# A change to a kernel

A Trainium2 kernel in Tile. Each change is traced through the code before it is run; then its result is given, and at the end why.

## The inputs

From the reference program:

~~~python
D_MODEL = 1024
BATCH = 1
SEQ = 256
DEPTH = 2
D_FF = 2752
HEAD_DIM = 64
HEAD_SLOTS = 16
NUM_BUCKETS = 32
T5_MAX_EXACT = 16
T5_MAX_DIST = 128
Q_BLOCK = 128
GATHER_Q_BLOCK = 32
RMS_EPS = 1e-6
NEG_INF = -1e30
MLA_HEADS = 8
MLA_NOPE = 64
MLA_ROPE = 32
MLA_V = 64
MLA_Q_LORA = 256
MLA_KV_LORA = 128
ROPE_THETA = 10000.0
NSA_HEADS = 8
NSA_GROUPS = 2
NSA_HPG = NSA_HEADS // NSA_GROUPS
NSA_CMP_LEN = 32
NSA_CMP_STRIDE = 16
NSA_CMP_HID = 256
NSA_SLC_BLOCK = 64
NSA_SLC_TOP = 8
NSA_WINDOW = 512
NSA_FORCED = 1e6
DIL_PAIRS = ((128, 1), (512, 4), (2048, 16))
DIL_HPG = 4
DIL_SLOTS = len(DIL_PAIRS) * DIL_HPG
MOBA_HEADS = 4
MOBA_BLOCK = 256
MOBA_TOP = 3
EV_SPLITS = (MLA_Q_LORA, MLA_KV_LORA, MLA_ROPE, NSA_HEADS * HEAD_DIM) + (NSA_GROUPS * HEAD_DIM,) * 6 + (3 * NSA_HEADS,)
EV_COLS = sum(EV_SPLITS)
EV_OUT = MLA_HEADS * MLA_V + NSA_HEADS * HEAD_DIM
OD_SPLITS = (DIL_SLOTS * HEAD_DIM,) * 3 + (MOBA_HEADS * HEAD_DIM,) * 3
OD_COLS = sum(OD_SPLITS)
def setup_inputs(seed: int = 0) -> dict:
    key = jax.random.key(seed)
    keys = iter(jax.random.split(key, 32))
    def nrm(shape, scale):
        return jax.random.normal(next(keys), shape, jnp.float32) * scale
    return {
        'x': nrm((BATCH, SEQ, D_MODEL), 1.0),
        'c': nrm((BATCH, D_MODEL), 1.0),
        't5_bias': nrm((NUM_BUCKETS, HEAD_SLOTS), 0.5),
        'ada_w': nrm((DEPTH, D_MODEL, 9 * D_MODEL), D_MODEL ** -0.5),
        'ada_b': nrm((DEPTH, 9 * D_MODEL), 0.02),
        'norm_g': 1.0 + nrm((DEPTH, 3, D_MODEL), 0.05),
        'ffn_w_in': nrm((DEPTH, 2, D_MODEL, 2 * D_FF), D_MODEL ** -0.5),
        'ffn_w_out': nrm((DEPTH, 2, D_FF, D_MODEL), D_FF ** -0.5),
        'ev_w_in': nrm((N_EVEN, D_MODEL, EV_COLS), D_MODEL ** -0.5),
        'ev_w_out': nrm((N_EVEN, EV_OUT, D_MODEL), EV_OUT ** -0.5),
        'mla_q_norm_g': 1.0 + nrm((N_EVEN, MLA_Q_LORA), 0.05),
        'mla_kv_norm_g': 1.0 + nrm((N_EVEN, MLA_KV_LORA), 0.05),
        'mla_w_uq': nrm((N_EVEN, MLA_Q_LORA, MLA_HEADS * (MLA_NOPE + MLA_ROPE)), MLA_Q_LORA ** -0.5),
        'mla_w_ukv': nrm((N_EVEN, MLA_KV_LORA, MLA_HEADS * (MLA_NOPE + MLA_V)), MLA_KV_LORA ** -0.5),
        'mla_qk_g': 1.0 + nrm((N_EVEN, 2, MLA_NOPE + MLA_ROPE), 0.05),
        'nsa_cmp_pe': nrm((N_EVEN, 2, NSA_CMP_LEN, HEAD_DIM), 0.1),
        'nsa_cmp_w1': nrm((N_EVEN, 2, NSA_CMP_LEN * HEAD_DIM, NSA_CMP_HID), (NSA_CMP_LEN * HEAD_DIM) ** -0.5),
        'nsa_cmp_w2': nrm((N_EVEN, 2, NSA_CMP_HID, HEAD_DIM), NSA_CMP_HID ** -0.5),
        'nsa_qk_g': 1.0 + nrm((N_EVEN, 2, HEAD_DIM), 0.05),
        'od_w_in': nrm((N_ODD, D_MODEL, OD_COLS), D_MODEL ** -0.5),
        'od_w_out': nrm((N_ODD, OD_OUT, D_MODEL), OD_OUT ** -0.5),
        'dil_qk_g': 1.0 + nrm((N_ODD, 2, HEAD_DIM), 0.05),
        'moba_qk_g': 1.0 + nrm((N_ODD, 2, HEAD_DIM), 0.05),
    }
def setup_inputs(seed=0):
    import zlib
    import numpy as np
    out = dict(_drawn_inputs(seed))
    spreads = {}
    factors = {'mla_q_norm_g': 8.0,
     'mla_kv_norm_g': 4.141,
     'mla_qk_g': 8.0,
     'nsa_cmp_pe': 4.83,
     'nsa_qk_g': 8.0,
     'dil_qk_g': 8.0,
     'moba_qk_g': 8.0}
    for name, (base, spread) in spreads.items():
        noise = np.random.default_rng([zlib.crc32(name.encode()), seed]).standard_normal(out[name].shape)
        drawn = base * np.exp(spread * noise) if base else spread * noise
        out[name] = jnp.asarray(drawn.astype(out[name].dtype))
    for name, factor in factors.items():
        out[name] = (out[name] * factor).astype(out[name].dtype)
    return out
~~~

## The kernel

This version passes the check below. Parts that the changes do not touch are left out, as marked.

~~~python
import math
from contextlib import ExitStack
import numpy as np
import concourse.bass as bass
import concourse.tile as tile
from concourse import mybir
from concourse._compat import with_exitstack
F32 = mybir.dt.float32
I32 = mybir.dt.int32
F32R = mybir.dt.float32r
AF = mybir.ActivationFunctionType
OP = mybir.AluOpType
AX = mybir.AxisListType
S = 256
# ... lines 15 to 36 left out
):
    nc = tc.nc
    V, A, G, T = nc.vector, nc.scalar, nc.gpsimd, nc.tensor
# ... lines 40 to 42 left out
    slots = ctx.enter_context(tc.tile_pool(name="slots", bufs=NS))
    hl = ctx.enter_context(tc.tile_pool(name="hl", bufs=HLN))
    keep = ctx.enter_context(tc.tile_pool(name="keep", bufs=1))
    small = ctx.enter_context(tc.tile_pool(name="small", bufs=4))
    psum = ctx.enter_context(tc.tile_pool(name="psum", bufs=4, space=bass.MemoryType.PSUM))
    dram = ctx.enter_context(tc.tile_pool(name="dram", bufs=1, space=bass.MemoryType.DRAM))
    ctx.enter_context(tc.manual_schedule())
    def acc():
        return psum.tile([128, 512], F32, tag="acc", name="acc")
    def wps():
        return psum.tile([128, 512], F32, tag="w", name="wps")
    jobs, tiles, done_flags = [], {}, []
# ... lines 55 to 61 left out
    live = []
    def pump():
        while nxt[0] < len(jobs):
# ... lines 65 to 74 left out
            t = slots.tile([128, SLOT], F32, name="slot")
# ... lines 76 to 102 left out
    def settle():
        while owed:
# ... lines 105 to 121 left out
        h = pool.tile([128, width], F32R, tag="H", name="H")
# ... lines 123 to 136 left out
    def piece(i):
        settle()
        while len(ready) <= i:
# ... lines 140 to 142 left out
    def pop(n=1, ahead=True):
# ... lines 144 to 146 left out
        while ahead and prep():
# ... lines 148 to 191 left out
                  lambda v: v.rearrange("p (k s c) -> p k s c", k=2, s=2), 128, 4 * n,
                  (h == 1 or u == 10) and kk + 2 == nk)
    def o_piece(f, u, ft):
        rows = 64 if (u, ft) == (10, 1) else 128
        add_piece(("o", f, u), lambda t: t[0:rows, 1024 * ft:1024 * ft + 1024], ident_dst, rows, 1024, ft == 1)
    def ffn_stream(f, ada, first=None):
        ada = list(ada)
        n = len(ada)
        share = [0, 1, 3, 5, 7, 8, 8] if first else [n * c // 5 for c in range(6)] + [n]
        phase[0] = f
        for c in range(6):
            for kh in range(4 if c < 5 else 2):
                if c == 0 and kh == 2 and first:
                    first()
                ab_job(f, c, kh)
            if c:
                o_job(f, 2 * c - 1)
            o_job(f, 2 * c)
            if f == 0 and c == 2:
                add_job("bias", lambda: write_bias())
            for a in ada[share[c]:share[c + 1]]:
                ada_job(*a)
        for u in range(11):
            if u == 0 and first:
                for uu in range(2):
                    for kp in range(2):
                        u_piece(f, uu, kp)
                for uu in range(2):
                    for kp in range(2, 4):
                        u_piece(f, uu, kp)
            elif not (u == 1 and first):
                for kp in range(4):
                    u_piece(f, u, kp)
            if 0 < u < 9:
                for ft in range(2):
                    o_piece(f, u - 1, ft)
        for u in range(8, 11):
            for ft in range(2):
                o_piece(f, u, ft)
    def norm_ada(n):
        i, b = divmod(n, 3)
        return [(i, 6 * b + s) for s in (0, 2, 1, 3)]
    def gate_ada(n):
        i, b = divmod(n, 3)
        return [(i, 6 * b + s) for s in (4, 5)]
# ... lines 237 to 247 stand in the diff
        m = (800, 920)[h]
        phase[0] = ("ev", -1)[h]
        for kh in range(4):
            add_job(("evi", h, kh), [(
                lambda t, m=m, d=d, n=n: t[:, 0:2 * m].rearrange("p (k c) -> p k c", k=2)[:, :, d:d + n],
                AP(ev_w_in, kh * 256 * 1720 + c, [[1720, 128], [128 * 1720, 2], [1, n]])) for d, c, n in EVC[h]])
            for k in range(2):
                add_piece(("evi", h, kh), lambda t, k=k, m=m: t[:, m * k:m * k + m], ident_dst, 128, m, k == 1)
            if (h, kh) in EVA:
                ada_job(*ev_ada.pop(0))
    add_job(("uq",), [
        (lambda t: t[:, 0:1536].rearrange("p (k c) -> p k c", k=2),
         AP(mla_w_uq, 0, [[768, 128], [128 * 768, 2], [1, 768]]))])
    add_job(("ukv",), [(lambda t: t[:, 0:1024], AP(mla_w_ukv, 0, [[1024, 128], [1, 1024]]))])
    for kv in range(2):
        for z in range(2):
            add_job(("w1", kv, z), [(
                lambda t: t[:, 0:2048].rearrange("p (k c) -> p k c", k=8),
                AP(nsa_cmp_w1, kv * 2048 * 256 + z * 1024 * 256, [[256, 128], [128 * 256, 8], [1, 256]]))])
    for a in ev_ada:
        ada_job(*a)
    for j in range(4):
        add_job(("evo", j), [(
            lambda t: t[:, 0:2048].rearrange("p (k c) -> p k c", k=2),
            AP(ev_w_out, 256 * j * D, [[D, 128], [128 * D, 2], [1, D]]))] if j < 2 else [(
                lambda t, g=g: t[64 * g:64 * g + 64, 0:2048].rearrange("p (k c) -> p k c", k=2),
                AP(ev_w_out, (512 + 256 * g + 128 * (j - 2)) * D, [[D, 64], [64 * D, 2], [1, D]])) for g in range(2)])
        for k in range(2):
            add_piece(("evo", j), lambda t, k=k: t[:, 1024 * k:1024 * k + 1024], ident_dst, 128, 1024, k == 1)
    ffn_stream(1, plan_ada["f1"])
    ffn_stream(2, plan_ada["f2"])
    od_ada = list(plan_ada["od"])
    for q in range(6):
        phase[0] = "od" if q < 2 else -1
        for kh in range(2):
            add_job(("odi", q, kh), [(
                lambda t: t[:, 0:2048].rearrange("p (k c) -> p k c", k=4),
                AP(od_w_in, kh * 512 * 3072 + (0, 1, 2, 4, 5, 3)[q] * 512, [[3072, 128], [128 * 3072, 4], [1, 512]]))])
            if q in (1, 3) and kh == 0:
                ada_job(*od_ada.pop(0))
            for k in range(2):
                add_piece(("odi", q, kh), lambda t, k=k: t[:, 1024 * k:1024 * k + 1024], ident_dst, 128, 1024, k == 1)
    for a in od_ada:
        ada_job(*a)
# ... lines 292 to 297 left out
    ffn_stream(3, plan_ada["f3"])
# ... lines 299 to 369 left out
    def half_mean(v, m):
        V.tensor_scalar(v, v, 0.5 / m, 0.5 * EPS, op0=OP.mult, op1=OP.add)
    modS, modG, gates = {}, {}, {}
    def ada_steps(i, s, factor, eng):
        b, q = divmod(s, 6)
        n = 3 * i + b
        st = []
        first = n == 0 and q in (0, 2)
        def begin():
            st.append(small.tile([128, 512], F32, tag="ada", name="ada", bufs=3))
            if q >= 4:
                G.memset(st[0], 0.0)
                G.dma_start(st[0][0:1, :], AP(ada_b, i * 9 * D + s * 512, [[512, 1], [1, 512]]))
        def part(jh, js):
            if not st:
                begin()
            w = take(("ada", i, s, jh))[:, 0:2048].rearrange("p (j c) -> p j c", j=4)
            c4 = cact[:, 4 * jh:4 * jh + 4]
            a = st[0]
            if eng is V:
                for j in js:
                    if first and j == 3:
                        if jh == 0:
                            st.append(acc())
                        for c in range(4):
                            T.matmul(st[1][:, c:c + 1], lhsT=w[:, 3, 128 * c:128 * c + 128], rhs=c4[:, 3:4],
                                     start=jh == 0 and c == 0, stop=False, skip_group_check=True)
                    elif jh == 0 and j == 0 and q < 4:
                        V.tensor_scalar(a, w[:, j], c4[:, j:j + 1], None, op0=OP.mult)
                    else:
                        V.scalar_tensor_tensor(a, w[:, j], c4[:, j:j + 1], a, op0=OP.mult, op1=OP.add)
            else:
                G.tensor_tensor(w, w, c4[:, :, None].to_broadcast([128, 4, 512]), op=OP.mult)
                G.tensor_tensor(w[:, 0:2], w[:, 0:2], w[:, 2:4], op=OP.add)
                if jh == 0 and q < 4:
                    G.tensor_tensor(a, w[:, 0], w[:, 1], op=OP.add)
                else:
                    G.tensor_tensor(w[:, 0], w[:, 0], w[:, 1], op=OP.add)
                    G.tensor_tensor(a, a, w[:, 0], op=OP.add)
            if js[-1] == 3:
                done(("ada", i, s, jh))
        def finA():
            if q >= 4:
                st.extend(keep.tile([128, 512], F32R, tag="ytmp", name="ahl", bufs=2) for _ in range(2))
                A.activation(st[1], st[0], AF.Copy)
                owed.append(lambda: V.tensor_tensor(st[2], st[0], st[1].bitcast(F32), op=OP.subtract))
        def finB():
            settle()
            ps = st[1] if first else (acc if n == 0 and q < 4 else wps)()
            if q >= 4:
                if q == 4:
                    gates[n] = keep.tile([128, D], F32, tag="gate", name="gate", bufs=1)
                for z in range(2):
                    T.matmul(ps, lhsT=onesr, rhs=st[1 + z], start=z == 0, stop=z == 1)
                A.activation(gates[n][:, (q - 4) * 512:(q - 3) * 512], ps, AF.Copy, scale=factor)
                return
            for c in range(4):
                T.matmul(ps[:, c:c + 1], lhsT=st[0][:, 128 * c:128 * c + 128], rhs=ones,
                         start=c == 0 and not first, stop=c == 3, skip_group_check=True)
            bcol = vec[i][:, 4 * s:4 * s + 4]
            c0 = 4 * (q % 2)
            if q < 2:
                if n not in modS:
                    modS[n] = const.tile([128, 8], F32, name=f"modS{n}")
                V.tensor_tensor(modS[n][:, c0:c0 + 4], ps[:, 0:4], bcol, op=OP.add)
            else:
                if n not in modG:
                    modG[n] = const.tile([128, 8], F32, name=f"modG{n}")
                o = modG[n][:, c0:c0 + 4]
                V.scalar_tensor_tensor(o, ps[:, 0:4], 1.0, bcol, op0=OP.add, op1=OP.add)
                V.tensor_tensor(o, o, vec[2][:, 8 * n + c0:8 * n + c0 + 4], op=OP.mult)
        cut = ((0, 1), (2, 3)) if eng is V else ((0, 1, 2, 3),)
        return begin, [(("ada", i, s, jh), lambda jh=jh, js=js: part(jh, js)) for jh in range(2) for js in cut], finA, finB
    bgq, fins, tick = [], [], [0]
    TRE, TRF, TRO = 3, 4, 4
    SPL = (1, 0, 0)
    LB = nc.sync, nc.sync, nc.sync
    OF = (7, 8, 9, 10)
    TTJ = 5
    PRE = 1
    OG, FG, RG = 3, 4, 1
    C0, NT = 1, 3
# ... lines 452 to 458 stand in the diff
        steps = [(3 * i + s // 6, ada_steps(i, s, 1.0 if (3 * i + s // 6) % 3 == 1 else 0.5, eng)) for i, s in lst]
        for z, (_, (_, parts, fa, fb)) in enumerate(steps):
            nb_ = steps[z + 1][1][0] if z + 1 < len(steps) and lst[z + 1][1] % 6 >= 4 else None
            def last(p=parts[-1][1], fa=fa, fb=fb, nb_=nb_, fbt=FBG if lst[z][1] % 6 >= 4 else FB):
                p()
                if nb_:
                    nb_()
                fins.append((tick[0] + 2, fa))
                fins.append((tick[0] + fbt, fb))
            for nm, p in parts[:-1]:
                bgq.append((index[nm], p))
            bgq.append((index[parts[-1][0]], last))
        if steps and lst[0][1] % 6 >= 4:
            steps[0][1][0]()
    def due(force=False):
        while fins and (force or fins[0][0] <= tick[0]):
            fins.pop(0)[1]()
    def bg(n=2):
        tick[0] += 1
        due()
        lim = index[pieces[npre[0]][0]] if npre[0] < len(pieces) else len(jobs)
        while bgq and n > 0 and bgq[0][0] < min(lim, nxt[0]):
            n -= 1
            bgq.pop(0)[1]()
    def bg_next():
        if len(fins) > 1:
            due(True)
        bgq.pop(0)[1]()
    def bg_flush():
        while bgq:
            bg_next()
        due(True)
    def xtile():
        return keep.tile([128, 1152], F32, tag="xn", name="xn", bufs=3)
    def norm_scale(t, v):
        r = small.tile([128, 1], F32, tag="nr", name="nr")
        rsqrt(r, v, 1)
        xn = xtile()[:, 0:D]
        V.tensor_scalar(xn, xs[t], r, None, op0=OP.mult)
        return xn
    def norm_turn(two, bank):
        pss = []
        for t, q, xn in two:
            pss.append(bank())
            for k in range(4):
                T.transpose(pss[-1][:, 128 * k:128 * k + 128], xn[:, (4 * q + k) * 128:(4 * q + k + 1) * 128], ident)
        return pss
    def norm_T(n, two, y, pss):
        yH, yL = y
        yts = []
        for z, ((t, q, _), ps) in enumerate(zip(two, pss)):
            yt = keep.tile([128, 4, 128], F32, tag="ytmp", name="ytmp", bufs=2)
            for k in range(4):
                kk = 4 * q + k
                src = ps[:, 128 * k:128 * k + 128]
                g, sh = modG[n][:, kk:kk + 1], modS[n][:, kk:kk + 1]
                if z == 0:
                    V.tensor_scalar(yt[:, k], src, g, sh, op0=OP.mult, op1=OP.add)
                else:
                    A.activation(yt[:, k], src, AF.Identity, bias=sh, scale=g)
            yts.append(yt)
        for yt, (t, q, _) in zip(yts, two):
            qs, tsl = slice(4 * q, 4 * q + 4), slice(128 * t, 128 * t + 128)
            A.activation(yH[:, t, qs], yt, AF.Copy)
# ... lines 523 to 547 left out
    class Block:
# ... lines 549 to 561 left out
        def tr(self, t, bank=wps):
# ... lines 563 to 567 left out
            norm_T(self.n + 1, two, self.y, norm_turn(two, bank))
# ... lines 569 to 585 left out
    def ffn(f, blk, ada, begin=None):
        n = (0, 2, 3, 5)[f]
        if not begin:
            bg_fill(ada)
        with (es0 if f == 0 else ExitStack()) as es:
# ... lines 591 to 594 left out
            if not begin:
                more()
            fp = fp0 if f == 0 else es.enter_context(tc.tile_pool(name=f"ffn{f}", bufs=2))
            st = {}
            o = None
            def mmU(ab, t, kp, m, h, l):
                yH, yL = blk.y
                for kk in range(2):
                    k = 2 * kp + kk
                    tsl = slice(128 * t, 128 * t + 128)
                    sl = slice(kk * 2 * m, (kk + 1) * 2 * m)
                    mm3(ab[:, 0:2 * m], yH[:, t, k], yL[:, t, k], h[:, sl], l[:, sl], k == 0, k == 7)
            def silu(u, ab, m, ts=(0, 1)):
                for t in ts:
                    s = fp.tile([128, 256], F32, tag="s", name="s", bufs=2)
                    A.activation(s[:, 0:m], ab[t][:, 0:m], AF.Silu)
                    gt = fp.tile([128, 256], F32, tag="g", name="g", bufs=4)
                    V.tensor_tensor(gt[:, 0:m], s[:, 0:m], ab[t][:, m:2 * m], op=OP.mult)
                    st[u, t] = gt
            def TT(u, ts, bank=wps):
                m = 256 if u < 10 else 192
                if ts[0] == 0:
                    st[u, "T"] = fp.tile([128, 2, 2, S], F32R, tag="gT", name="gT", bufs=3)
                gT = st[u, "T"]
                ps = bank()
                for ft in range(2):
                    mm = min(128, m - 128 * ft)
                    for t in ts:
                        T.transpose(ps[0:mm, 256 * ft + 128 * t:256 * ft + 128 * t + 128],
                                    st[u, t][:, 128 * ft:128 * ft + mm], ident)
                tsl = slice(128 * ts[0], 128 * ts[-1] + 128)
                if m == 256:
                    split_evac((gT[:, 0, :, tsl], gT[:, 1, :, tsl]),
                               ps.rearrange("p (f c) -> p f c", f=2)[:, :, tsl])
                else:
                    for ft, mm in ((0, 128), (1, 64)):
                        split_evac((gT[0:mm, 0, ft, tsl], gT[0:mm, 1, ft, tsl]),
                                   ps[0:mm, 256 * ft + 128 * ts[0]:256 * ft + 128 * ts[-1] + 128])
            def O(u, t, ft, h, l, qs=(0, 1)):
                mm = 64 if (u, ft) == (10, 1) else 128
                gT = st[u, "T"]
                tsl = slice(128 * t, 128 * t + 128)
                for q in qs:
                    sl = slice(512 * q, 512 * q + 512)
                    mm3(o[t][q], gT[0:mm, 0, ft, tsl], gT[0:mm, 1, ft, tsl], h[0:mm, sl], l[0:mm, sl],
                        u == 0 and ft == 0, u == 10 and ft == 1)
            def step():
                pop()
                bg(1)
            if begin:
                abs_ = begin(mmU)
                bg_fill(ada)
                for u in range(2):
                    silu(u, abs_[u], 256)
                late_setup()
            else:
                abs_ = [[wps(), wps()] for _ in range(2)]
                blk.res(1, AHF)
                for j in range(HLN + XN):
                    mmU(abs_[j // 4][0], 0, j % 4, 256, *piece(j))
                    if j == TRF:
                        piece(HLN + XN - 1)
                        blk.tr(1, acc)
                silu(0, abs_[0], 256, (0,))
                for j in range(HLN + XN):
                    mmU(abs_[j // 4][1], 1, j % 4, 256, *piece(0))
                    pop()
                    if j == 3:
                        silu(0, abs_[0], 256, (1,))
                    if j == TTJ:
                        TT(0, (0, 1), acc)
                for j in range(HLN + XN, 8):
                    for t in range(2):
                        mmU(abs_[1][t], t, j % 4, 256, *piece(0))
                    step()
                silu(1, abs_[1], 256)
            o = [[acc(), acc()] for _ in range(2)]
            if begin:
                TT(0, (0, 1))
            for ft in range(2):
                for t in range(2):
                    O(0, t, ft, *piece(0))
                step()
            for u in range(2, 11):
                m = 256 if u < 10 else 192
                ab = [wps(), wps()]
                for kp in range(4):
                    for t in range(2):
                        mmU(ab[t], t, kp, m, *piece(0))
                    if kp == 0:
                        TT(u - 1, (0, 1))
                    step()
                silu(u, ab, m)
                if u == 10:
                    bg_flush()
                    break
                if begin and u == 8:
                    setup_cm.__exit__(None, None, None)
                    more()
# ... lines 694 to 726 left out
    def attention(ap, units, stile, lag, fill=lambda i: None):
        n = len(units)
        nbmax = max(len(u["br"]) for u in units)
        st = {}
        def s0(i):
            u = units[i]
            st[i] = []
            for qT, kT, _, _ in u["br"]:
                ps = wps()
                T.matmul(ps[:, 0:128], lhsT=qT[:, 0:128], rhs=kT[:, 0:128], start=True, stop=True)
                T.matmul(ps[:, 128:384], lhsT=qT[:, 128:256], rhs=kT[:, 0:256], start=True, stop=True)
                st[i].append(ps)
        def logits(i):
# ... lines 740 to 742 left out
            for b, (_, _, M, _) in enumerate(u["br"]):
                ps = st[i][b]
# ... lines 745 to 752 left out
            st[i] = (s, nm)
        def exps(i):
            s, nm = st[i]
# ... lines 756 to 760 left out
            st[i] = (s, den)
        def scale(i):
            u = units[i]
            nb = len(u["br"])
            p, den = st[i]
# ... lines 766 to 778 left out
        def turns(i):
            p, _ = st[i]
            pss = []
            for b in range(len(units[i]["br"])):
                ps = acc()
# ... lines 784 to 786 left out
            st[i] = pss
        def out_of(i):
            pt = ap.tile([128, nbmax, 384], F32, tag="PT", name="PT", bufs=2)
            for b, ps in enumerate(st[i]):
# ... lines 791 to 794 left out
            st[i] = pt
        def s3(i):
            pair = [(units[j], st.pop(j), j % 2) for j in (i - 1, i)]
            o = acc()
            first = True
            if "extra" in units[i]:
                units[i]["extra"](o)
                first = False
            for b in range(nbmax):
                for z in range(2):
                    for u, pt, hp in pair:
# ... lines 806 to 809 left out
                        T.matmul(o[64 * hp:64 * hp + 64, 128 * z:256], lhsT=v[z], rhs=pt[:, b, 256 * z:256 + 128 * z],
                                 start=first and b == 0 and z == 0, stop=b == nb - 1 and z == 1,
                                 skip_group_check=True)
            st["o"] = (units[i]["dst"], o)
        def s4():
            if "o" in st:
                d, o = st.pop("o")
# ... lines 817 to 842 left out
    def out_proj(oT, nj, n):
        o = [[acc(), acc()] for _ in range(2)]
# ... lines 845 to 852 left out
            for t in range(2):
                mm(t, j, *piece(0))
            pop()
        for t in range(2):
            for j in range(HLN - 1):
                split[0] = G if t and j < OG else V
                mm(t, nj - HLN + j, *piece(0 if t else j))
                if t:
                    pop()
            for q in range(2):
                mm(t, nj - 1, *piece(0 if t else HLN - 1), qr=(q,))
            split[0] = V
            if t:
                blk.tr(0)
                pop()
            else:
                blk.res(0)
        return blk
    def load_bias(dst, b0, eng):
        for a in range(0, 128, NCOPY):
            eng.dma_start(dst[a:a + NCOPY], AP(scr, b0 * NCOPY * 384 + 127 - a,
                                             [[383, NCOPY], [NCOPY * 384, dst.shape[1]], [1, 256]]))
    def even(blk, ada):
        bg_fill(ada)
        pa = [[acc(), acc()] for _ in range(2)]
        pb = []
        def mm(a, h, t, k, ph, pl):
            yH, yL = blk.y
            tsl = slice(128 * t, 128 * t + 128)
            for z, (d, _, n) in enumerate(EVC[h]):
                mm3(a[t][z][:, 0:n], yH[:, t, k], yL[:, t, k], ph[:, d:d + n], pl[:, d:d + n], k == 0, k == 7)
        def proj1(k0, k1):
            for k in range(k0, k1):
                for t in range(2):
                    mm(pb, 1, t, k, *piece(0))
                pop()
                bg(PB[k])
        with tc.tile_pool(name="hlev", bufs=4) as ph:
            open_extra(ph, 4, ("ev",), 800)
            blk.res(1, AHE)
            for k in range(8):
                mm(pa, 0, 0, k, *piece(k))
                if k == TRE:
                    piece(7)
                    blk.tr(1)
# ... lines 898 to 903 stand in the diff
            vml = [ep.tile([128, 8, 64], F32, name=f"vml{t}") for t in range(2)]
            qT = ep.tile([128, 4, S], F32, name="qTn")
            kT = ep.tile([128, 2, S], F32, name="kTn")
            gt = ep.tile([128, 2, 24], F32, name="gt")
            VB = ep.tile([128, 4, 2, 64], F32, name="VB")
            PcT = ep.tile([128, S], F32, name="PcT")
            hT = ep.tile([128, 128], F32, name="hT")
            cc = ep.tile([30, 2, 64], F32, name="cc")
            kcT = ep.tile([128, 2, 16], F32, name="kcT")
            Pc = ep.tile([128, 16, 16], F32, name="Pc")
            w2 = ep.tile([128, 2, 2, 64], F32, name="w2")
            G.dma_start(w2, AP(nsa_cmp_w2, 0, [[64, 128], [256 * 64, 2], [128 * 64, 2], [1, 64]]))
            G.memset(kcT, 0.0)
            G.memset(Pc, 0.0)
            e1_cm = tc.tile_pool(name="ev1", bufs=1)
            e1 = e1_cm.__enter__()
            rtab = e1.tile([128, 2, 2, 2, 32], F32, name="rtab")
            for t in range(2):
                for q in range(2):
                    G.tensor_tensor(rtab[:, t, q, 0, :], rope[:, t, 0:32], ropeg[:, q, :], op=OP.mult)
                    G.tensor_tensor(rtab[:, t, q, 1, 0:16], rope[:, t, 32:48], ropeg[:, q, 16:32], op=OP.mult)
                    G.tensor_tensor(rtab[:, t, q, 1, 16:32], rope[:, t, 48:64], ropeg[:, q, 0:16], op=OP.mult)
            def rot(dst, src, nh, tab):
                t1 = e1.tile([128, 8, 32], F32, name="rot1", tag="rot1")
                t2 = e1.tile([128, 8, 32], F32, name="rot2", tag="rot2")
                G.tensor_tensor(t1[:, 0:nh], src, tab[:, None, 0, :].to_broadcast([128, nh, 32]), op=OP.mult)
                G.tensor_tensor(t2[:, 0:nh, 0:16], src[:, :, 16:32],
                                tab[:, None, 1, 0:16].to_broadcast([128, nh, 16]), op=OP.mult)
                G.tensor_tensor(t2[:, 0:nh, 16:32], src[:, :, 0:16],
                                tab[:, None, 1, 16:32].to_broadcast([128, nh, 16]), op=OP.mult)
                G.tensor_tensor(dst, t1[:, 0:nh], t2[:, 0:nh], op=OP.add)
            pb.extend([wps(), wps()] for _ in range(2))
            proj1(0, 2)
            c32 = ((0, 256, 256), (256, 384, 128), (384, 416, 32))
            cqn = [e1.tile([128, 416], F32, name=f"cqn{t}") for t in range(2)]
            kn = [ep.tile([128, 2, 128], F32, name=f"kn{t}") for t in range(2)]
            qn = ep.tile([128, 2, 4, 2, 64], F32, name="qn")
            jk = xtile()
            ss = small.tile([128, 2, 3], F32, tag="mss", name="mss")
            rr = small.tile([128, 2, 3], F32, tag="mrr", name="mrr")
            for t in range(2):
                for q, (c0, c1, m) in enumerate(c32):
                    A.activation(jk[:, 0:c1 - c0], pa[t][0][:, c0:c1], AF.Square, accum_out=ss[:, t, q:q + 1])
            kcd = xtile()[:, 0:1024].rearrange("p (t a b c) -> p t a b c", t=2, a=4, b=2)
            for t in range(2):
                A.activation(kcd[:, t], pa[t][1][:, 0:256].rearrange("p (a c) -> p a c", a=4)[:, :, None, :]
                             .to_broadcast([128, 4, 2, 64]), AF.Copy)
            for q, (_, _, m) in enumerate(c32):
                half_mean(ss[:, :, q], m)
            rsqrt(rr.rearrange("p a b -> p (a b)"), ss.rearrange("p a b -> p (a b)"), 6)
            for t in range(2):
                V.tensor_copy(kn[t][:, 0], pa[t][1][:, 256:384])
                for q, (c0, c1, _) in enumerate(c32):
                    V.tensor_scalar(cqn[t][:, c0:c1], pa[t][0][:, c0:c1], rr[:, t, q:q + 1], None, op0=OP.mult)
            krt = e1.tile([128, 2, 32], F32, name="krt")
            for t in range(2):
                rot(krt[:, t:t + 1], cqn[t][:, None, 384:416], 1, rtab[:, t, 1])
            proj1(2, 4)
            cT = e1.tile([128, 3, S], F32, name="cT")
            for q in range(3):
                ps = acc()
                for t in range(2):
                    T.transpose(ps[:, 128 * t:128 * t + 128], cqn[t][:, 128 * q:128 * q + 128], ident)
                scaled_evac(cT[:, q, :], ps[:, 0:256], vcol(32 + q))
            T4 = keep.tile([128, 4, S], F32, tag="gate", name="T4", bufs=1)
            for t in range(2):
                ps = acc()
                for a in range(4):
                    T.transpose(ps[:, 128 * a:128 * a + 128], kcd[:, t, a].rearrange("p a c -> p (a c)"), ident)
                pv = ps.rearrange("p (a c) -> p a c", a=4)
                V.tensor_copy(T4[0:64, :, 128 * t:128 * t + 128], pv[0:64])
                if t == 0:
                    V.tensor_copy(T4[64:128, :, 0:127], pv[64:128, :, 1:128])
                else:
                    V.tensor_copy(T4[64:128, :, 127:255], pv[64:128])
            AA = xtile()[:, 0:1024].rearrange("p (v i a) -> p v i a", v=2, i=16)
            G.memset(AA[:, :, :, 30:32], 0.0)
            for kv in range(2):
                pe = vec[3][:, 16 * kv:16 * kv + 16]
                for g in range(2):
                    src = T4[:, 2 * kv + g, :].rearrange("p (n r) -> p r n", r=16)
                    for z in range(2):
                        G.tensor_tensor(AA[:, kv, 8 * z:8 * z + 8, 15 * g:15 * g + 15],
                                        src[:, 0:16:2, z:z + 15],
                                        pe[:, 8 * z:8 * z + 8, None].to_broadcast([128, 8, 15]), op=OP.add)
            proj1(4, 6)
            wuq = take(("uq",))[:, 0:1536].rearrange("p (k c) -> p k c", k=2)
            qps = [[acc(), acc()] for _ in range(2)]
            for t in range(2):
                for z, (c0, c1) in enumerate(((0, 480), (480, 768))):
                    for k in range(2):
                        T.matmul(qps[t][z][:, 0:c1 - c0], lhsT=cT[:, k, 128 * t:128 * t + 128],
                                 rhs=wuq[:, k, c0:c1], start=k == 0, stop=k == 1)
            done(("uq",))
            hsp = ((0, 5), (5, 8))
            ssq = small.tile([128, 2, 16], F32, tag="ssq", name="ssq")
            rq = small.tile([128, 2, 16], F32, tag="rq", name="rq")
            for t in range(2):
                jk = xtile()
                for z, (h0, h1) in enumerate(hsp):
                    A.activation(jk[:, h0 * 96:h1 * 96], qps[t][z][:, 0:(h1 - h0) * 96], AF.Square)
                jq = jk[:, 0:768].rearrange("p (h c) -> p h c", c=96)
                V.tensor_reduce(ssq[:, t, 0:8], jq[:, :, 0:64], axis=AX.X, op=OP.add)
                V.tensor_reduce(ssq[:, t, 8:16], jq[:, :, 64:96], axis=AX.X, op=OP.add)
            half_mean(ssq[:, :, 0:8], 64)
# ... lines 1009 to 1025 left out
            kps = [[acc(), acc()] for _ in range(2)]
# ... lines 1027 to 1051 left out
            ph = acc()
# ... lines 1053 to 1065 left out
            def turn(src, dst, sc, t):
                for hh in range(2):
                    ps = acc()
# ... lines 1069 to 1094 left out
            with tc.tile_pool(name="ev2", bufs=1) as e2:
# ... lines 1096 to 1106 left out
                def nsaT(t):
                    tsl = slice(128 * t, 128 * t + 128)
                    ps = acc()
# ... lines 1110 to 1112 left out
                    ps = acc()
# ... lines 1114 to 1116 left out
                def fold():
                    hold["p"] = acc()
# ... lines 1119 to 1128 left out
                def c1():
                    hv = hT.rearrange("p (v k c) -> p v k c", v=2, k=2)
                    pc = hold["p"] = acc()
# ... lines 1132 to 1137 left out
                def c2():
                    ps = hold["p"] = acc()
                    T.matmul(ps[:, 0:64], lhsT=cp[0:30, CP_SEL:CP_SEL + 128], rhs=cc[:, 1], start=True, stop=True)
                    half_mean(sk, 64)
                    rsqrt(rk, sk, 1)
                    V.tensor_scalar(kcn, cc[:, 0:1, :].to_broadcast([30, 2, 64]), rk, None, op0=OP.mult)
                    A.activation(vrep, ps[:, 0:64], AF.Copy)
                def c3():
                    ps = hold["p"] = acc()
                    T.transpose(ps[:, 0:30], kcn.rearrange("p a c -> p (a c)"), ident[0:30, 0:30])
                    for g in range(2):
                        gs = slice(64 * g, 64 * g + 64)
                        V.tensor_scalar(kcT[gs, g, 0:15], ps[gs, 15 * g:15 * g + 15], gk["n"][gs], None, op0=OP.mult)
                def c4():
                    V.tensor_tensor(VB.rearrange("p a g c -> p (a g) c"), vrep[:, None, :].to_broadcast([128, 8, 64]),
                                    cp[:, CP_HM:CP_HM + 8, None].to_broadcast([128, 8, 64]), op=OP.mult)
                    ps = hold["p"] = acc()
                    psv = ps[:, 0:256].rearrange("q (t h n) -> q t h n", t=2, h=8)
                    for t in range(2):
                        for p in range(4):
                            T.matmul(psv[:, t, 2 * p:2 * p + 2, :], lhsT=qT[:, p, 128 * t:128 * t + 128], rhs=kcT,
                                     start=True, stop=True)
                def c5():
                    psv = hold["p"][:, 0:256].rearrange("q (a n) -> q a n", n=16)
                    V.tensor_tensor(Sc, psv[:, :, 0:15], bias_c.rearrange("q t h n -> q (t h) n"), op=OP.add)
                    V.tensor_reduce(cm, Sc, axis=AX.X, op=OP.max)
                    V.tensor_tensor(Sc, Sc, cm[:, :, None].to_broadcast([128, 16, 15]), op=OP.subtract)
                    A.activation(Sc, Sc, AF.Exp)
                def c6():
                    S4 = Sc.rearrange("q (t h) n -> q t h n", t=2)
                    V.tensor_tensor(S4, S4, mc01[:, :, None, :].to_broadcast([128, 2, 8, 15]), op=OP.mult)
                    V.tensor_reduce(cd, Sc, axis=AX.X, op=OP.add)
                    V.tensor_scalar(cd, cd, 1e-30, None, op0=OP.max)
                    V.reciprocal(cd, cd)
                    c4d = cd.rearrange("q (t p g) -> q t p g", t=2, g=2)
                    V.tensor_tensor(c4d, c4d, gt.rearrange("q t (g p b) -> q t p g b", g=2, p=4)[:, :, :, :, 0], op=OP.mult)
                    V.tensor_tensor(Pc[:, :, 0:15], Sc, cd[:, :, None].to_broadcast([128, 16, 15]), op=OP.mult)
                def c7():
                    ps = hold["p"] = acc()
                    for t in range(2):
                        T.transpose(ps[:, 128 * t:128 * t + 128],
                                    Pc[:, 8 * t:8 * t + 8, :].rearrange("q h n -> q (h n)"), ident)
                def c8():
                    V.tensor_copy(PcT, hold["p"][:, 0:256])
                chain = [c0, c1, c2, c3, c4, c5, c6, c7, c8]
                def fill(i):
                    if i == C0 - 1:
                        fold()
                    if i in (NT, NT + 1):
                        nsaT(i - NT)
                    if C0 <= i < C0 + 9:
                        chain[i - C0]()
                    bg(PA[i])
                    if i >= 13:
                        prep(True)
                gv = gt.rearrange("q t (h b) -> q h b t", b=3)
                o2 = []
                def dst2(p):
                    if not o2:
                        o2.append(ybuf(1, F32R).rearrange("p (j z c) -> p j z c", j=4, z=2))
                    return o2[0][:, p, 0, :], o2[0][:, p, 1, :]
                def mk2(p, g):
                    h = 4 * g + p
                    def extra_(o_):
                        T.matmul(o_[:, 0:256], lhsT=VB[:, p].rearrange("p g c -> p (g c)"), rhs=PcT, start=True,
                                 stop=False, skip_group_check=True)
                    gs = slice(64 * g, 64 * g + 64)
                    return dict(br=[(qT[gs, p, :], kT[gs, b, :], ba[:, h, :],
                                     [vn[t][:, b, 64 * g:64 * g + 64] for t in range(2)]) for b in range(2)],
                                extra=extra_, gate=gv[:, h, 1:3, :], dst=lambda: dst2(p))
                units = [dict(br=[(qTm[:, h, :], kTm[:, h, :], cmask, [vml[t][:, h, :] for t in range(2)])],
                              dst=(oT[:, h // 2, 0, :], oT[:, h // 2, 1, :])) for h in range(8)]
                sx = [xtile().rearrange("p (b c) -> p b c", b=3) for _ in range(3)]
                free = [(x, b) for x in range(3) for b in range(3)]
                def ring(nb_):
                    got = [free.pop(0) for _ in range(nb_)]
                    free.extend(got)
                    return [sx[x][:, b] for x, b in got]
                attention(e2, units + [mk2(p, g) for p in range(4) for g in range(2)], ring, 2, fill)
                bg_flush()
                return out_proj(lambda j: (oT[:, j, 0], oT[:, j, 1]) if j < 4 else
                                (o2[0][:, j - 4, 0], o2[0][:, j - 4, 1]), 8, 1)
    def odd(blk, ada):
        bg_fill(ada)
        def mm(a, t, kp, h, l):
            yH, yL = blk.y
            tsl = slice(128 * t, 128 * t + 128)
            for kk in range(2):
                k = 2 * kp + kk
                mm3(a[t], yH[:, t, k], yL[:, t, k], h[:, 512 * kk:512 * kk + 512],
                    l[:, 512 * kk:512 * kk + 512], k == 0, k == 7)
        a01 = [[acc(), acc()] for _ in range(2)]
        with tc.tile_pool(name="hlod", bufs=4) as ph:
            open_extra(ph, 4, ("od",))
            blk.res(1, AHO)
            for j in range(8):
                mm(a01[j // 4], 0, j % 4, *piece(j))
                if j == TRO:
                    piece(7)
                    blk.tr(1)
# ... lines 1238 to 1241 left out
        with tc.tile_pool(name="od", bufs=1) as op_:
# ... lines 1243 to 1283 left out
            def proj(c):
                a = [(wps if c == 2 else acc)() for _ in range(2)]
                for kp in range(4):
# ... lines 1287 to 1289 left out
                    if c < 2 + POB:
                        bg(1)
# ... lines 1292 to 1294 left out
            def trans(c):
                for qn, m, h0, kind in nat.pop(c, []):
                    for t in range(2):
                        ps = wps()
# ... lines 1299 to 1311 left out
            with tc.tile_pool(name="od2", bufs=1) as o2:
# ... lines 1313 to 1328 left out
                def fill(i):
                    bg(PO[i])
# ... lines 1331 to 1333 left out
    def transpose_rows(r):
        n = rows[r].shape[0]
        ps = acc()
        T.transpose(ps[:, 0:n], rows[r], ident[0:n, 0:n])
        A.activation(vec[r], ps[:, 0:n], AF.Copy)
    def late_setup():
# ... lines 1340 to 1344 left out
        for k in range(4):
            ps = acc()
# ... lines 1347 to 1352 left out
        ps = acc()
# ... lines 1354 to 1361 left out
    def startup(mmU):
        ab = [[wps(), wps()] for _ in range(2)]
        bg_fill(norm_ada(0))
# ... lines 1365 to 1382 left out
        pss = norm_turn(two[0], acc)
# ... lines 1384 to 1387 left out
        for q in range(2):
            due(True)
            norm_T(0, two[q], blk0.y, pss)
            if q == 0:
                piece(3)
                pss = norm_turn(two[1], acc)
# ... lines 1394 to 1405 left out
    blk = ffn(0, blk0, plan_ada["f0"], begin=startup)
    blk = even(blk, plan_ada["ev"])
    with ExitStack() as es12:
        blk = ffn(1, blk, plan_ada["f1"])
        blk = ffn(2, blk, plan_ada["f2"])
    blk = odd(blk, plan_ada["od"])
    ffn(3, blk, plan_ada["f3"])
# ... lines 1413 to 1451 left out
def kernel(**inputs):
# ... lines 1453 to 1460 left out
    for name, a in every:
        a = _np.ascontiguousarray(a)
        arrays[f"in_{name}_dram"] = a
        args.append(nc.dram_tensor(f"in_{name}_dram", a.shape, _mybir.dt.from_np(a.dtype), kind="ExternalInput").ap())
    for i, (shape, dtype) in enumerate(_OUTS):
        dt = _mybir.dt.from_np(_np.dtype(dtype))
        args.append(nc.dram_tensor(f"out_{i}_dram", shape, dt, kind="ExternalOutput").ap())
# ... lines 1468 to 1471 left out
~~~

## The check

Each version is built for the chip and then run in the instruction-level simulator with its race detector on. The run must end, and the outputs must be finite and agree with the reference within bounds. A version can fail by a data race, a semaphore race, a deadlock, NaN or inf, wrong values, a read of memory that it has not written, or a refusal by the build. The simulator fills memory that was never written with NaN and refuses most reads of bytes that still belong to an earlier tile. Tile gives a tile its slot at its first write; tiles of one tag take their slots in the order in which the code first writes them, while other ready work may be reordered; a deadlock over slots is found when the kernel is built. The race detector takes semaphore waits and drains, with what follows from them, as order. Queue order serves between TensorE's matmuls and transposes, except in the row-tile case below; on another engine it does not order a compute instruction's write after an earlier compute instruction's read, whatever the distance. It also counts as data races, when nothing orders them, two engines on one PSUM bank and 32-partition quadrant, reads included; two matmuls from different row tiles of one tiling mode into one bank and quadrant; and two Pool instructions in which different Q7 cores both read or both write the same 16 partitions, the cores being counted from each operand's start partition. A wait on an engine's compute instruction covers its earlier compute instructions. Most reads of SBUF or PSUM bytes last written under another tensor's name are refused, padding included.

## Change 1, to the kernel above

~~~diff
--- before.py
+++ after.py
@@ -237,11 +237,11 @@
     add_job("x", lambda: [nc.sync.dma_start(xs[t], AP(x_in, t * 128 * D, [[D, 128], [1, D]])) for t in range(2)])
     for a in norm_ada(0)[0:2]:
         ada_job(*a)
-    plan_ada = {"f0": gate_ada(0) + norm_ada(1) + norm_ada(2)[0:2], "ev": gate_ada(1) + norm_ada(2)[2:4],
+    plan_ada = {"f0": gate_ada(0) + norm_ada(1) + norm_ada(2)[0:2], "ev": norm_ada(2)[2:4] + gate_ada(1),
                 "f1": gate_ada(2) + norm_ada(3) + norm_ada(4)[0:2], "f2": norm_ada(4)[2:4] + gate_ada(3) + norm_ada(5),
                 "od": gate_ada(4), "f3": gate_ada(5)}
     ffn_stream(0, plan_ada["f0"], first=lambda: [ada_job(*a) for a in norm_ada(0)[2:4]])
-    EVA = ((0, 2), (1, 0), (1, 2))
+    EVA = ((0, 0), (0, 2), (1, 0), (1, 2))
     EVC = (((0, 0, 416), (416, 928, 384)), ((0, 416, 512), (512, 1312, 408)))
     ev_ada = [(*a, (jh,)) for a in plan_ada["ev"] for jh in range(2)]
     for h in range(2):
@@ -452,7 +452,8 @@
     AHE, AHF, AHO = 1, 1, 1
     FB, FBG = 5, 5
     PA = 1, 1, 1, 1, 1, 1, 1, 1, 1, 1, 1, 1, 1, 1, 1, 1, 1, 1, 1, 0
-    PB = 1, 1, 1, 1, 1, 1, 1, 1
+    PC = 1, 1, 1, 1, 1, 1, 1, 1
+    PB = 0, 0, 0, 0, 1, 1, 1, 1
     PO = 1, 1, 1, 1, 1, 1, 1, 1, 1, 1, 1, 0
     POB = 2
     def bg_fill(lst, eng=V):
@@ -898,6 +899,7 @@
             for k in range(8):
                 mm(pa, 0, 1, k, *piece(0))
                 pop()
+                bg(PC[k])
             close_extra()
         with tc.tile_pool(name="ev", bufs=1) as ep:
             vn = [ep.tile([128, 2, 128], F32, name=f"vn{t}") for t in range(2)]
~~~

### Trace

1. Hunks in order.
 - `plan_ada["ev"]` becomes (0,13), (0,15), (0,10), (0,11); it was 10, 11, 13, 15.
 - `EVA` has four places instead of three, so four of the eight "ada" jobs sit among the "evi" jobs. This touches the "slot" tag.
 - `PC` is new (eight ones) and `PB` is zero for k = 0..3.
 - The t = 1 loop of `even` gains `bg(PC[k])`. This moves `part`, `finA` and `finB`, hence the "ada" tiles and a PSUM tile.

2. Job order. `ev_ada` starts 13/jh0, 13/jh1, 15/jh0, 15/jh1. These follow evi(0,0), (0,2), (1,0) and (1,2); the four gate jobs follow "w1". Does `bg_fill` walk the same order? It takes `plan_ada["ev"]`, and `index[nm]` looks names up, so both lists agree. This closes.

3. Gate start. With (0,13) first, `lst[0][1] % 6` is 1, so no `begin` is called at once. For z = 1 the next entry is 10 (10 % 6 = 4), so its `begin` runs in the last part of 15. `if not st: begin()` covers 13 and 15. For q < 4 the first part writes `a` with `V.tensor_scalar(a, w[:, j], ...)` before any accumulation. No unwritten read here.

4. Tag "gate", bufs=1: T4 is taken after `proj1(2, 4)`, and `gates[1]` in `finB` of 10. Could the gate now come before T4? The parts of 10 follow all of 13 and 15, so its `finB` is later than before. T4's last readers are the Pool adds ahead of `proj1(4, 6)`. This closes.

5. New loop by hand. Each `bg` adds one to `tick`, calls `due()`, then runs up to n parts. `ada_steps` on V gives four parts per step, `cut = ((0, 1), (2, 3))` for two jh. With tick t0 before the loop:
 - k=0, tick t0+1: 13, jh 0, first cut.
 - k=1: 13, jh 0, second cut.
 - k=2: 13, jh 1, first cut.
 - k=3, tick t0+4: the last part of 13; `fins` gets (t0+6, finA) and (t0+9, finB), as FB is 5.
 - k=7: tick t0+8.
 `piece(7)` was demanded earlier at `k == TRE`, so evi(0,3) is loaded and both jobs of 13, which precede it, are below both limits at k=0.

6. Where is tick t0+9? After the loop come `pb.extend([wps(), wps()] for _ in range(2))` and `proj1(0, 2)`. In `proj1`, k=0 first runs `mm(pb, 1, t, k, ...)` for both t, writing all four `pb` tiles, then `pop()`, then `bg(PB[0])`. `PB[0]` is 0, but `tick[0] += 1` and `due()` precede the count test. So the `finB` of 13 runs there.

7. What does it take? Here n = 2, q = 1, `first` is False, and `ps = ... (acc if n == 0 and q < 4 else wps)()` gives `wps`. The pool "psum" has bufs=4 for tag "w", and all four slots hold `pb`. The fifth tile's first write is `T.matmul(ps[:, c:c + 1], lhsT=st[0]..., rhs=ones, ...)`; it needs a `pb` tile released.

8. Can a `pb` tile be released? Each is accumulated by `mm3(..., k == 0, k == 7)` until proj1's k=7, and is needed after that. Those matmuls for k=1..7 come later in the code on TensorE. The kernel enters `tc.manual_schedule()`. The Trainium skill's TensorE page states that matmuls start and complete in program order; only weight loads are pulled ahead. So the `ps` matmul waits for `pb`, while `pb`'s remaining matmuls wait behind it.

9. Did the old timing meet this? Formerly the first four parts ran at proj1's k=0..3, and FBG = 5 from k=3 falls one tick after k=7. No `finB` fell inside proj1. The new loop pulls the first one forward by eight ticks. If the parts of 13 slipped some ticks, `finB` would fall at a later k of proj1, in the same trap. An earlier hidden tick in `blk.res` could move it to k=7 of the new loop; those lines are left out, and `blk.res(1, AHE)` shows no bg count.

10. Remaining places. 15/jh1 follows evi(1,2) and may wait for `PB[4]`; it would then be done at k=4 and 5, before `take(("uq",))`. The "ada" tag has three buffers for steps used in turn. Neither adds an earlier fault.

11. The weighing: the slot cycle on tag "w" at proj1's k=0 is met first and does not depend on data; the build should find it. The one doubt is whether the scheduler could move later `pb` matmuls ahead of the blocked one; manual scheduling speaks against it. Forecast: deadlock.

Verdict before the run: it deadlocks (chance of passing: 14 in 100).

### Result

The version deadlocked.

~~~text
DeadlockException: Deadlock detected!
Tile wps_2246 (needed by I-2247, InstMatmult from kernel.py::427) is waiting for a slot of tag 'w' of pool 'psum' (bufs=4); all of that tag's slots are held by wps_2226, wps_2227, wps_2228, wps_2229.
Tile H_2264 (needed by I-2266, InstActivation from kernel.py::125) is waiting for a slot of tag 'H' (without tag= or offset=, a tile's tag is its name) of pool 'hl' (bufs=4); all of that tag's slots are held by H_2112, H_2132, H_2144, H_2242.
Tile slot_2268 (needed by I-2269, InstDMACopy from kernel.py::77) is waiting for a slot of tag 'slot' (without tag= or offset=, a tile's tag is its name) of pool 'slots' (bufs=8); all of that tag's slots are held by slot_2118, slot_2121, slot_2123, slot_2150, slot_2152, slot_2154, slot_2173, slot_2175.
If the tiles on a line above must be live at the same time, raise bufs= for their tag or give some of them another tag.
  line 1470, in kernel: with _tile.TileContext(nc) as tc:
~~~

## Trying a fix

Steps 5 to 8 found it. `wps_2246` is the `ps` of the `finB` of (0,13), and `wps_2226` to `wps_2229` are the four `pb` tiles that fill tag "w". The added `bg(PC[k])` sets the timing; the "H" and "slot" lines likely follow. The repair can run that `finB` before `pb` is first written.

~~~diff
--- before.py
+++ after.py
@@ -901,4 +901,5 @@
                 pop()
                 bg(PC[k])
+            due(True)
             close_extra()
         with tc.tile_pool(name="ev", bufs=1) as ep:
~~~

`due(True)` drains `fins` after the t = 1 loop, when tag "w" should be free, even if the last part of (0,13) slipped to k=7. The last part of (0,15) should come no sooner than proj1's k=5, putting its `finB` five ticks later, past k=7. Gate steps now finish inside `attention`, with `finB` of 10 before `finA` of 11. The risk is left-out users of "ytmp" or slots there; a pass is likelier. Chance of passing: 77 in 100.

The patched version passed the check.

The pass confirms that draining `fins` before `pb` cures the fault for the check; the patched version was not run on a chip. `due(True)` runs this `finB` one tick before it would fall due. That (0,15) finishes no sooner than proj1's k=5 is a guess at left-out prefetch limits, but the patch does not rest on it. Finished in the new loop, its `finB` would be drained by `due(True)` too; no part runs at proj1's k=0..3, where `PB` is 0; and from k=4 on, five ticks lead past k=7. No other printed place needs mending.

## Why change 1 failed

The deciding rule comes from the code and the message: tag "w" has bufs=4, a tile gets its slot at its first write, and each `pb` tile stays open until `k == 7`. The remaining `pb` matmuls stand behind `finB`'s matmul on TensorE, so no slot is freed. The earlier passing kernel had no `bg` in the t = 1 loop; its first `finB` fell due one tick after k=7.

On a chip. The build stops while the instructions are being ordered, so no program exists and nothing reaches a chip.

The trace in hindsight. The forecast was right, for the right cause. Steps 6 to 8 decided it, and their count of ticks holds.

Step 5's limits and step 9's `blk.res` doubt rested on left-out lines. The message places the failure after the first `pb` matmuls, where step 6 put it, and with no further tick needed to reach it. Step 11's doubt about reordering is settled by the deadlock. No second fault showed once the patched version drained `fins` ahead of `pb`.

To carry over. When background work is moved earlier, recompute the tick at which each delayed finisher falls due, even where the call's count is 0. Then check which PSUM tag it takes, and whether open accumulations hold all of that tag's slots with their remaining matmuls still behind it.
